# A change to a kernel

A Trainium2 kernel in Tile for eight cores. Each change is traced through the code before it is run; then its result is given, and at the end why.

## The inputs

From the reference program:

~~~python
D_MODEL = 2048
BATCH = 1
SEQ = 256
DEPTH = 1
POOL_WIDTH = D_MODEL // 2
POOL_WINDOWS = (2, 4, 8, 16)
POOL_GROUP = POOL_WIDTH // len(POOL_WINDOWS)
LRU_WIDTH = D_MODEL // 2
LRU_HEADS = 8
LRU_HEAD_DIM = LRU_WIDTH // LRU_HEADS
CONV_WIDTH = 4
LRU_C = 8.0
MIX_WIDTH = POOL_WIDTH + LRU_WIDTH
IN_PROJ_WIDTH = POOL_WIDTH + 2 * LRU_WIDTH
PEER_HEADS = 8
PEER_N_KEYS = 128
PEER_N_EXPERTS = PEER_N_KEYS * PEER_N_KEYS
PEER_D_KEY = 256
PEER_HALF = PEER_D_KEY // 2
PEER_TOPK = 16
PEER_CHUNK = 128
EPS = 1e-6
CHUNK = 64
Q_BLOCK = 128
SB_HEADS = 8
SB_HEAD_DIM = 128
D_SB = SB_HEADS * SB_HEAD_DIM
D_CONV = D_MODEL // 2
CONV_WIDTH_2 = 31
D_FF = 4 * D_MODEL
IN_SPLITS = (D_SB, D_SB, D_SB, D_CONV, D_CONV, D_MODEL, D_MODEL)
D_IN = sum(IN_SPLITS)
_drawn_inputs = setup_float32
def setup_float32(seed=0):
    out = dict(first_inputs(seed))
    for name, value in second_inputs(seed + 1).items():
        if name != "x":
            out[name + "_2"] = value
    return out
def setup_float32(seed=0):
    import zlib
    import numpy as np
    out = dict(_drawn_inputs(seed))
    spreads = {}
    factors = {'pool_b': 3.428,
     'gate_a_b': 22.026,
     'gate_x_b': 21.4,
     'g_pre_mix_2': 3.081,
     'g_conv_ln_2': 46.533,
     'b_conv_ln_2': 44.447,
     'g_post_mix_2': 10.321,
     'g_pre_mlp_2': 32.573,
     'g_post_mlp_2': 62.31,
     'b_in_2': 4.02,
     'b_dw_2': 5.443}
    for name, (base, spread) in spreads.items():
        noise = np.random.default_rng([zlib.crc32(name.encode()), seed]).standard_normal(out[name].shape)
        drawn = base * np.exp(spread * noise) if base else spread * noise
        out[name] = __import__('jax').numpy.asarray(drawn.astype(out[name].dtype))
    for name, factor in factors.items():
        out[name] = (out[name] * factor).astype(out[name].dtype)
    return out
def setup_inputs():
    return {k: jnp.asarray(v).astype(jnp.bfloat16) for k, v in setup_float32(0).items()}
~~~

## The kernel

This version passes the check below.

~~~python
import numpy as np
import ml_dtypes
from concourse import mybir
import concourse.bass as bass
from concourse.kernels.custom_comms import mesh
AX = ("core_a", "core_b", "hbm")
PAIR = ("core_a", "core_b")
RG = [list(range(8))]
ACT = mybir.ActivationFunctionType
ALU = mybir.AluOpType
BF = mybir.dt.bfloat16
F32 = mybir.dt.float32
HF = mybir.dt.float16
U32 = mybir.dt.uint32
D = 2048
S = 256
EPS = 1e-6
def input_shard_spec():
    return {
        "pool_w": (None, PAIR, None, "hbm"),
        "pool_b": (None, PAIR, "hbm"),
        "pool_scale": (None, AX),
        "conv_w": (None, None, AX),
        "conv_b": (None, AX),
        "gate_a_w": (None, AX, None, None),
        "gate_a_b": (None, AX, None),
        "gate_x_w": (None, AX, None, None),
        "gate_x_b": (None, AX, None),
        "lru_lambda": (None, AX),
        "peer_wq": (None, None, AX),
        "peer_keys1": (None, AX, None, None),
        "peer_keys2": (None, AX, None, None),
        "peer_u": (None, AX, None),
        "peer_v": (None, AX, None),
        "w_dw_2": (None, None, AX),
        "b_dw_2": (None, AX),
        "g_conv_ln_2": (None, AX),
        "b_conv_ln_2": (None, AX),
        "w_sb_out_2": (None, None, AX),
        "w_conv_out_2": (None, None, AX),
        "w_o_2": (None, AX, None),
        "w_up_2": (None, None, AX),
        "w_down_2": (None, AX, None),
    }
def _const_pack():
    p = np.arange(128)[:, None]
    f = np.arange(128)[None, :]
    ident = (p == f).astype(np.float32)
    iota = np.broadcast_to(f, (128, 128)).astype(np.float32)
    lt = (p < f).astype(np.float32)
    gt = (p > f).astype(np.float32)
    return np.concatenate([ident, iota, lt, gt], axis=1).astype(ml_dtypes.bfloat16)
def _pool_pack():
    out = np.zeros((8, 256, 256), np.float32)
    s0 = np.arange(256)[:, None]
    s1 = np.arange(256)[None, :]
    for c in range(8):
        w = 2 << (c // 2)
        m = ((s1 - s0) >= 0) & ((s1 - s0) < w)
        out[c] = m / np.minimum(s1 + 1, w) - (s0 == s1)
    return out.astype(np.float16)
def kernel(tc, ins, outs):
    nc = tc.nc
    out = outs[0]
    cpack = nc.inline_tensor(_const_pack(), name="cpack")
    ppack = nc.inline_tensor(_pool_pack(), name="ppack")
    pid = nc.sync.partition_id()
    def bc(ap, dim, n):
        a = ap.unsqueeze(dim)
        shp = list(a.shape)
        shp[dim] = n
        return a.to_broadcast(shp)
    from contextlib import ExitStack
    with ExitStack() as ctx:
        wp = ctx.enter_context(tc.tile_pool(name="wp", bufs=1))
        kp = ctx.enter_context(tc.tile_pool(name="kp", bufs=1))
        xp = ctx.enter_context(tc.tile_pool(name="xp", bufs=2))
        psp = ctx.enter_context(tc.tile_pool(name="psp", bufs=4, space=bass.MemoryType.PSUM))
        pst = ctx.enter_context(tc.tile_pool(name="pst", bufs=3, space=bass.MemoryType.PSUM))
        pss = ctx.enter_context(tc.tile_pool(name="pss", bufs=1, space=bass.MemoryType.PSUM))
        def wu(shape, dt=BF):
            return wp.tile(shape, dt, name="wu", tag="wu", bufs=17)
        def wv2(shape, dt=BF):
            return wp.tile(shape, dt, name="wv", tag="wv", bufs=16)
        def wx(shape, dt=BF):
            return wp.tile(shape, dt, name="wx", tag="wx", bufs=4)
        def b8(shape, dt=BF):
            return kp.tile(shape, dt, name="b8", tag="b8", bufs=6)
        class Arena:
            def __init__(self):
                self.t, self.o = None, 2048
            def __call__(self, shape, dt=F32):
                n = int(np.prod(shape[1:]))
                w = n if dt == F32 else (n + 1) // 2
                if self.o + w > 2048:
                    self.t, self.o = b8([128, 2048], F32), 0
                v = self.t[0:shape[0], self.o:self.o + w]
                self.o += w
                if dt != F32:
                    v = v.bitcast(dt)
                if len(shape) == 3:
                    v = v.rearrange("p (a b) -> p a b", a=shape[1])
                return v
        def kt(shape, dt=BF, name="k"):
            return kp.tile(shape, dt, name=name)
        def mm_ps(shape=(128, 512), dt=F32):
            return psp.tile(list(shape), dt, name="mm", tag="mm")
        def tr_ps(shape, dt=BF):
            return pst.tile(list(shape), dt, name="tr", tag="tr")
        def sm_ps(shape, dt=F32):
            return pss.tile(list(shape), dt, name="sm", tag="sm")
        NOSYNC = mybir.DependencyInfo(mybir.DependencyClass.NoSync, mybir.DependencyReason.DATA)
        SYNC = mybir.DependencyInfo(mybir.DependencyClass.Sync, mybir.DependencyReason.DATA)
        last = {}
        def pin(i):
            e = str(i.ins.engine)
            if e in last:
                tc.add_manual_dep(i.ins, last[e], NOSYNC, reason="order")
            last[e] = i.ins.name
            return i
        def mmul(*a, **k):
            return pin(nc.tensor.matmul(*a, **k))
        def tpose(*a, **k):
            return pin(nc.tensor.transpose(*a, **k))
        def act(*a, **k):
            return pin(nc.scalar.activation(*a, **k))
        def acopy(*a, **k):
            return pin(nc.scalar.copy(*a, **k))
        def table(name):
            pin(nc.scalar.preload_act_table_set(name))
        NLE, EXPT, GELU = "natural_log_exp_and_others", "exp_and_others", "gelu_apprx_tanh_and_others"
        flip = [0]
        def evac(o, i):
            flip[0] ^= 1
            if flip[0]:
                nc.vector.tensor_copy(o, i)
            else:
                acopy(o, i)
        wq_hist = []
        wlim = [1 << 30]
        gate = [None]
        def wdma(o, i):
            ins_ = pin(nc.sync.dma_start(out=o, in_=i))
            n = int(np.prod(o.shape[1:])) * 2
            tot = 0
            for prev, pn in reversed(wq_hist):
                if tot + pn > wlim[0]:
                    tc.add_manual_dep(ins_.ins, prev.ins.name, SYNC, reason="throttle")
                    break
                tot += pn
            if gate[0] is not None:
                tc.add_manual_dep(ins_.ins, gate[0], SYNC, reason="gate")
            wq_hist.append((ins_, n))
            return ins_
        xn = [wx([128, D]) for t in range(2)]
        for t in range(2):
            nc.sync.dma_start(out=xn[t][:], in_=ins["x"][0, t * 128:(t + 1) * 128, :])
        stG = kt([16, 128], name="stG")
        nc.scalar.dma_start(out=stG[:], in_=ins["norm1_g"].rearrange("l (k p) -> (l k) p", p=128))
        table(NLE)
        cst = kt([128, 512], name="cst")
        nc.scalar.dma_start(out=cst[:], in_=cpack[:, :])
        ident = cst[:, 0:128]
        iota = cst[:, 128:256]
        mlt = cst[:, 256:384]
        identh = kt([128, 128], HF, name="identh")
        nc.vector.tensor_copy(identh[:], ident)
        onesb = kt([128, 128], name="onesb")
        nc.vector.memset(onesb[:], 1.0)
        epst = kt([128, 1], F32, name="epst")
        nc.vector.memset(epst[:], EPS)
        stA = kt([22, 128], name="stA")
        row = 0
        def ld(src, n):
            nonlocal row
            nc.gpsimd.dma_start(out=stA[row:row + n, :], in_=src)
            r = row
            row += n
            return r
        r_cw = ld(ins["conv_w"].rearrange("l k p -> (l k) p"), 4)
        r_cb = ld(ins["conv_b"][:, :], 1)
        r_ga = ld(ins["gate_a_b"].rearrange("l g p -> (l g) p"), 1)
        r_gx = ld(ins["gate_x_b"].rearrange("l g p -> (l g) p"), 1)
        r_lm = ld(ins["lru_lambda"][:, :], 1)
        r_pb = ld(ins["pool_b"].rearrange("l g p -> (l g) p"), 1)
        r_psc = ld(ins["pool_scale"][:, :], 1)
        r_bdw = ld(ins["b_dw_2"][:, :], 1)
        r_gln = ld(ins["g_conv_ln_2"][:, :], 1)
        r_bln = ld(ins["b_conv_ln_2"][:, :], 1)
        r_bin = row
        gpid = nc.gpsimd.partition_id()
        ld(ins["b_in_2"][:, 0:5120].rearrange("l (j n) -> (l j) n", n=1024)[:, bass.ds(gpid * 128, 128)], 5)
        for j in range(2):
            ld(ins["b_in_2"][:, bass.ds(gpid * 256 + 5120 + 2048 * j, 256)].rearrange("l (k p) -> (l k) p", p=128), 2)
        gaw = kt([128, 2, 128], name="gaw")
        nc.gpsimd.dma_start(out=gaw[:, 0, :], in_=ins["gate_a_w"][0, 0, :, :])
        nc.gpsimd.dma_start(out=gaw[:, 1, :], in_=ins["gate_x_w"][0, 0, :, :])
        pA = kt([128, 2, 256], HF, name="pA")
        nc.gpsimd.dma_start(out=pA[:], in_=ppack.rearrange("c (t p) s -> p (c t) s", p=128)[:, bass.ds(gpid * 2, 2), :])
        plw = kt([128, 2, 128], name="plw")
        nc.gpsimd.dma_start(out=plw[:], in_=ins["pool_w"].rearrange("l g (t p) j -> p (l g t) j", p=128))
        xo = wx([32, D])
        nc.gpsimd.dma_start(out=xo[:], in_=ins["x"].rearrange("b s d -> (b s) d")[bass.ds(gpid * 32, 32), :])
        stB = kt([127, 128], name="stB")
        for j, nm in enumerate(["norm2_g", "norm_f_g", "g_pre_mix_2", "g_post_mix_2", "g_pre_mlp_2", "g_post_mlp_2"]):
            src = ins[nm]
            src = src.rearrange("(k p) -> k p", p=128) if len(src.shape) == 1 else src.rearrange("l (k p) -> (l k) p", p=128)
            nc.gpsimd.dma_start(out=stB[16 * j:16 * j + 16, :], in_=src)
        nc.gpsimd.dma_start(out=stB[96:127, :], in_=ins["w_dw_2"].rearrange("l k p -> (l k) p"))
        kk = kt([128, 2, 128], name="kk")
        nc.gpsimd.dma_start(out=kk[:, 0, :], in_=ins["peer_keys1"][0, 0, :, :])
        nc.gpsimd.dma_start(out=kk[:, 1, :], in_=ins["peer_keys2"][0, 0, :, :])
        win = [wu([128, 4, 512]) for _ in range(4)]
        wv = ins["w_in"].rearrange("l (k p) n -> p (l k) n", p=128)
        poff = nc.sync.snap((pid // 2) * 256)
        for g in range(4):
            ks = slice(4 * g, 4 * g + 4)
            wdma(win[g][:, :, 256:384], wv[:, ks, bass.ds(pid * 128 + 1024, 128)])
        for g in range(4):
            ks = slice(4 * g, 4 * g + 4)
            wdma(win[g][:, :, 384:512], wv[:, ks, bass.ds(pid * 128 + 2048, 128)])
        for g in range(4):
            ks = slice(4 * g, 4 * g + 4)
            wdma(win[g][:, :, 0:256], wv[:, ks, bass.ds(poff, 256)])
        class Quarters:
            def __init__(self, view, nk):
                self.view, self.nk, self.t = view, nk, {}
            def load(self, c):
                for i in range(self.nk // 2):
                    w = wv2([128, 2, 512])
                    wdma(w[:], self.view[:, 2 * i:2 * i + 2, 512 * c:512 * c + 512])
                    self.t[c, i] = w
            def tile(self, k, d):
                return self.t[d // 4, k // 2][:, k % 2, (d % 4) * 128:(d % 4 + 1) * 128]
        wov = ins["w_out"].rearrange("l (h k p) n -> p (l h) k n", h=2, p=128)
        wout = []
        for c in range(4):
            w = wv2([128, 2, 512])
            wdma(w[:], wov[:, :, bass.ds(pid, 1), 512 * c:512 * c + 512].rearrange("p h k n -> p (h k) n"))
            wout.append(w)
        wlim[0] = 6144
        uraw = []
        for i in range(16):
            if i == 6:
                wqv = ins["peer_wq"].rearrange("l (k p) n -> p (l k) n", p=128)
                wqs = []
                for g in range(2):
                    w = wx([128, 8, 256])
                    wdma(w[:], wqv[:, 8 * g:8 * g + 8, :])
                    wqs.append(w)
            pr = []
            for h in range(2):
                w = wv2([128, 1024])
                wdma(w[:], ins["peer_u"][0, i * 128:(i + 1) * 128, h * 1024:(h + 1) * 1024])
                pr.append(w)
            uraw.append(pr)
        def dcol(pair, d):
            return pair[d // 8][:, (d % 8) * 128:(d % 8 + 1) * 128]
        ones_f = kt([128, 128], F32, name="ones_f")
        nc.vector.memset(ones_f[:], 1.0)
        ones_c = kt([8, 128], F32, name="ones_c")
        nc.vector.memset(ones_c[:], 1.0 / 1024)
        iota8 = kt([128, 128, 8], name="iota8")
        nc.gpsimd.tensor_copy(iota8[:], bc(iota, 2, 8))
        ltri_f = kt([128, 128], F32, name="ltri_f")
        nc.vector.tensor_copy(ltri_f[:], cst[:, 384:512])
        def small_t(st_, n, name):
            pv = kt([128, n], F32, name=name)
            ps = tr_ps([128, n])
            tpose(ps[:], st_[:], ident[0:n, 0:n])
            nc.vector.tensor_copy(pv[:], ps[:])
            return pv
        pvG = small_t(stG, 16, "pvG")
        zT = b8([128, 16, S], HF)
        rss = []
        for t in range(2):
            junk = b8([128, D])
            ssq = xp.tile([128, 1], F32, name="ssq")
            act(junk[:], xn[t][:], ACT.Square, accum_out=ssq[:])
            ms = xp.tile([128, 1], F32, name="ms0")
            act(ms[:], ssq[:], ACT.Ln, bias=epst[:], scale=1.0 / D)
            rs = xp.tile([128, 1], F32, name="rs0")
            act(rs[:], ms[:], ACT.Exp, scale=-0.5)
            rss.append(rs)
        for t in range(2):
            zn = b8([128, D], HF)
            nc.vector.tensor_scalar(zn[:], xn[t][:], rss[t][:], None, ALU.mult)
            tk = slice(t * 128, (t + 1) * 128)
            for g in range(2):
                ps = tr_ps([128, 8, 128], HF)
                for k in range(8):
                    c = 8 * g + k
                    tpose(ps[:, k, :], zn[:, c * 128:(c + 1) * 128], identh[:])
                n = 4 if g else 8
                nc.vector.tensor_tensor(zT[:, 8 * g:8 * g + n, tk], ps[:, 0:n, :], bc(pvG[:, 8 * g:8 * g + n], 2, 128), ALU.mult)
                for k in range(n, 8):
                    act(zT[:, 8 * g + k, tk], ps[:, k, :], ACT.Copy, scale=pvG[:, 8 * g + k:8 * g + k + 1])
        uT = []
        def load_uT(n):
            for _ in range(n):
                i = len(uT)
                w = wu([128, 16, 128])
                for g in range(2):
                    ps = tr_ps([128, 8, 128])
                    for k in range(8):
                        tpose(ps[:, k, :], dcol(uraw[i], 8 * g + k), ident)
                    (acopy if uT_act[0] else evac)(w[:, 8 * g:8 * g + 8, :], ps[:])
                uT.append(w)
        uT_act = [False]
        ar = Arena()
        xlp = ar([128, S + 4])
        nc.vector.memset(xlp[:, 0:3], 0.0)
        ps_x = mm_ps([128, S])
        for k in range(16):
            mmul(ps_x[:], win[k // 4][:, k % 4, 256:384], zT[:, k, :], start=(k == 0), stop=(k == 15))
        acopy(xlp[:, 3:S + 3], ps_x[:])
        pvA = small_t(stA, 22, "pvA")
        def pa(r):
            return pvA[:, r:r + 1]
        lam = pa(r_lm)
        sc = kt([128, 8], F32, name="sc")
        act(sc[:, 0:1], lam, ACT.Abs)
        act(sc[:, 1:2], sc[:, 0:1], ACT.Exp, scale=-1.0)
        act(sc[:, 2:3], sc[:, 1:2], ACT.Ln, bias=1.0)
        table(EXPT)
        nc.vector.tensor_scalar(sc[:, 3:4], lam, 0.0, None, ALU.min)
        nc.vector.tensor_tensor(sc[:, 4:5], sc[:, 3:4], sc[:, 2:3], ALU.subtract)
        nc.vector.tensor_scalar(sc[:, 5:6], sc[:, 4:5], 8.0, None, ALU.mult)
        c8 = sc[:, 5:6]
        nc8 = kt([128, 1], F32, name="nc8")
        nc.vector.tensor_scalar(nc8[:], c8, -1.0, None, ALU.mult)
        hb = kt([128, 2], F32, name="hb")
        nc.vector.tensor_scalar(hb[:], pvA[:, r_ga:r_ga + 2], 0.5, None, ALU.mult)
        xc = ar([128, S])
        nc.vector.tensor_scalar(xc[:], xlp[:, 0:S], pa(r_cw), pa(r_cb), ALU.mult, ALU.add)
        for j in range(1, 4):
            nc.vector.scalar_tensor_tensor(xc[:], xlp[:, j:j + S], pa(r_cw + j), xc[:], ALU.mult, ALU.add)
        xcb = ar([128, S], HF)
        nc.vector.tensor_copy(xcb[:], xc[:])
        ps_g = mm_ps([128, S])
        for k in range(16):
            mmul(ps_g[:], win[k // 4][:, k % 4, 384:512], zT[:, k, :], start=(k == 0), stop=(k == 15))
        gl = ar([128, S])
        acopy(gl[:], ps_g[:])
        g2 = ar([128, S])
        act(g2[:], ps_g[:], ACT.Square)
        nc.vector.tensor_scalar(g2[:], g2[:], 0.044715, 1.0, ALU.mult, ALU.add)
        nc.vector.tensor_tensor(g2[:], g2[:], gl[:], ALU.mult)
        uN = ar([128, 2, 256], HF)
        def pool_proj(t):
            ps = mm_ps([128, 256])
            for k in range(16):
                mmul(ps[:], zT[:, k, t * 128:(t + 1) * 128], win[k // 4][:, k % 4, 0:256], start=(k == 0), stop=(k == 15))
            return ps
        ps0 = pool_proj(0)
        gt_ = []
        for h in range(2):
            ps = mm_ps([128, S])
            mmul(ps[:], gaw[:, h, :], xcb[:], start=True, stop=True)
            th = ar([128, S])
            act(th[:], ps[:], ACT.Tanh, bias=hb[:, h:h + 1], scale=0.5)
            nc.vector.tensor_scalar(th[:], th[:], 0.5, 0.5, ALU.mult, ALU.add)
            gt_.append(th)
        nc.vector.tensor_copy(uN[:, 0, :], ps0[:])
        act(g2[:], g2[:], ACT.Tanh, scale=0.7978845608028654)
        nc.vector.scalar_tensor_tensor(g2[:], g2[:], 1.0, gl[:], ALU.add, ALU.mult)
        av = ar([128, S])
        act(av[:], gt_[0][:], ACT.Exp, scale=c8)
        tv = ar([128, S])
        act(tv[:], gt_[0][:], ACT.Tanh, scale=nc8[:])
        table(NLE)
        a2 = ar([128, S])
        nc.vector.tensor_tensor(a2[:], av[:], av[:], ALU.mult)
        nc.vector.scalar_tensor_tensor(a2[:], a2[:], 1.0, tv[:], ALU.add, ALU.mult)
        nc.vector.tensor_scalar(a2[:], a2[:], 1e-18, None, ALU.max)
        ps1 = pool_proj(1)
        nc.vector.tensor_copy(uN[:, 1, :], ps1[:])
        act(a2[:], a2[:], ACT.Ln)
        act(a2[:], a2[:], ACT.Exp, scale=0.5)
        bv = ar([128, S])
        nc.vector.tensor_tensor(bv[:], gt_[1][:], xc[:], ALU.mult)
        nc.vector.tensor_tensor(bv[:], bv[:], a2[:], ALU.mult)
        hv = ar([128, S])
        nc.vector.tensor_tensor_scan(hv[:], av[:], bv[:], 0.0, ALU.mult, ALU.add)
        yT = ar([128, 2, S], HF)
        nc.vector.scalar_tensor_tensor(yT[:, 1, :], hv[:], 0.5, g2[:], ALU.mult, ALU.mult)
        dT = ar([128, 2, S], HF)
        for c in range(2):
            ps = mm_ps([128, S])
            for t in range(2):
                mmul(ps[:], uN[:, t, c * 128:(c + 1) * 128], pA[:, t, :], start=(t == 0), stop=(t == 1))
            acopy(dT[:, c, :], ps[:])
        load_uT(2)
        ps = mm_ps([128, S])
        for c in range(2):
            mmul(ps[:], plw[:, c, :], dT[:, c, :], start=(c == 0), stop=(c == 1))
        nc.vector.tensor_scalar(yT[:, 0, :], ps[:], pa(r_pb), pa(r_psc), ALU.add, ALU.mult)
        CH = ((0, 6), (6, 12), (12, 16))
        def partial_rs(lhs, rhs, nk, dt_, idm, post, between=None):
            pt = b8([128, 4096], dt_)
            rv = b8([128, 4096], dt_)
            def part(t, c):
                return t[:, 256 * CH[c][0]:256 * CH[c][1]].rearrange("p (s f) -> p s f", s=8)
            def finish(c):
                d0, d1 = CH[c]
                if between is not None:
                    between(c)
                acc = mm_ps([128, 32 * (d1 - d0)])
                for r in range(8):
                    mmul(acc[:], idm, part(rv, c)[:, r, :], start=(r == 0), stop=(r == 7))
                flush()
                post(c, acc[:].rearrange("p (k t) -> p k t", t=32))
            last_c = len(CH) - 1
            with tc.collective(replica_groups=RG, shared_outs=[rv[:]], sems=len(CH)) as cc:
                for c, (d0, d1) in enumerate(CH):
                    for d in range(d0, d1, 2):
                        ps = mm_ps([128, 2, 256])
                        for j in range(2):
                            for k in range(nk):
                                mmul(ps[:, j, :], lhs(k, d + j), rhs(k), start=(k == 0), stop=(k == nk - 1))
                        for j in range(2):
                            o = (d - d0 + j) * 32
                            evac(part(pt, c)[:, :, o:o + 32], ps[:, j, :].rearrange("p (s t) -> p s t", s=8))
                    inc = cc.remote_dma_broadcast_einops(part(rv, c), part(pt, c), remote_sem=cc.sems[c], rearrange="R p S f -> S p R f")
                    cc.wait_inc(cc.sems[c], inc, acquire=[part(rv, c)])
                    if nk > 2 and 1 <= c:
                        finish(c - 1)
                gate[0] = cc.last_trigger.ins.name
            for c in range(last_c if nk > 2 else 0, last_c + 1):
                finish(c)
            flush()
        todo = []
        def flush():
            for f in todo:
                f()
            todo.clear()
        pvB = xT = kT = None
        def late_params():
            nonlocal pvB, xT, kT
            pvB = small_t(stB, 127, "pvB")
            xT = kt([128, 16, 32], name="xT")
            ps = tr_ps([128, 16, 32])
            for k in range(16):
                tpose(ps[:, k, :], xo[:, k * 128:(k + 1) * 128], ident[0:32, 0:32])
            acopy(xT[:], ps[:])
            kT = kt([128, 2, 128], F32, name="kT")
            ps = tr_ps([128, 2, 128])
            for h in range(2):
                tpose(ps[:, h, :], kk[:, h, :], ident)
            acopy(kT[:], ps[:])
        def n512(name, dt=F32, bufs=1):
            return xp.tile([128, 16, 32], dt, name=name, tag=name, bufs=bufs)
        def n32(name):
            return xp.tile([128, 32], F32, name=name, tag=name)
        class Stats:
            def __init__(self, n):
                self.ps = [(sm_ps if j == 0 else mm_ps)([128, 32])[:] for j in range(n)]
            def sq(self, j, c, src):
                act(self.put(j, c, src.shape[1]), src, ACT.Square)
            def put(self, j, c, n):
                q = xp.tile([128, 6, 32], BF, name="sq", tag="sq", bufs=8)
                def run():
                    for k in range(n):
                        mmul(self.ps[j], onesb[:], q[:, k, :], start=(c == 0 and k == 0), stop=(c == -1 and k == n - 1))
                todo.append(run)
                return q[:, 0:n, :]
        def rsqrt(src, name):
            l = n32("lnr")
            act(l[:], src, ACT.Ln, bias=epst[:], scale=1.0 / D)
            r = n32(name)
            act(r[:], l[:], ACT.Exp, scale=-0.5)
            return r
        def hc(t, c):
            return t[:, 8 * c:8 * c + 8, :]
        def cc_(t, c):
            return t[:, CH[c][0]:CH[c][1], :]
        def st_c(c):
            return -1 if c == len(CH) - 1 else c
        def mul_bc(o, a, r):
            nc.vector.tensor_tensor(o, a, bc(r[:], 1, 8), ALU.mult)
        def gvec(j, c):
            return bc(pvB[:, 16 * j + CH[c][0]:16 * j + CH[c][1]], 2, 32)
        def gather(fill):
            al = b8([128, 2, 8, 8, 32], HF)
            zp = kp.tile([128, 2, 8, 32], HF, name="zpre", tag="zpre")
            with tc.collective(replica_groups=RG, shared_outs=[al[:]], sems=2) as cc:
                for c in range(2):
                    fill(c, zp[:, c])
                    inc = cc.remote_dma_broadcast_einops(
                        al[:, c].rearrange("p r k t -> p r (k t)"), zp[:, c].rearrange("p k t -> p (k t)"),
                        remote_sem=cc.sems[c], repeat="R p f -> S p R f")
                    cc.wait_inc(cc.sems[c], inc, acquire=[al[:, c]])
                gate[0] = cc.last_trigger.ins.name
            return lambda k: al[:, k // 8, :, k % 8, :]
        def v3(ap):
            return ap.rearrange("p (r t) -> p r t", r=8)
        def mm16(outs_, lhs, z):
            for hh in range(2):
                for o, l in zip(outs_, lhs):
                    for k in range(8 * hh, 8 * hh + 8):
                        mmul(v3(o), l(k), z(k), start=(k == 0), stop=(k == 15))
        h1 = kt([128, 16, 32], F32, name="h1")
        hg = n512("hg")
        st = Stats(1)
        def post1(c, acc):
            nc.vector.tensor_tensor(cc_(h1, c), cc_(xT, c), acc, ALU.add)
            st.sq(0, st_c(c), cc_(h1, c))
            nc.vector.tensor_tensor(cc_(hg, c), cc_(h1, c), gvec(0, c), ALU.mult)
        partial_rs(lambda k, d: wout[d // 4][:, k, (d % 4) * 128:(d % 4 + 1) * 128], lambda k: yT[:, k, :], 2, HF, identh[:], post1,
                   lambda c: late_params() if c == 0 else load_uT(1))
        rs = rsqrt(st.ps[0], "ra")
        table(GELU)
        z2a = gather(lambda c, o: mul_bc(o, hc(hg, c), rs))
        load_uT(3)
        uT_act[0] = True
        wlim[0] = 8192
        vwl = Quarters(ins["peer_v"][0].rearrange("(k p) n -> p k n", p=128), 16)
        vwl.load(0)
        vwl.load(1)
        aSt = b8([128, 16, S])
        nU = [0]
        def expert_act(n):
            for _ in range(n):
                i = nU[0]
                ps = mm_ps([128, S])
                mm16([ps[:]], [lambda k: uT[i][:, k, :]], z2a)
                act(aSt[:, i, :], ps[:], ACT.Gelu_apprx_tanh)
                nU[0] += 1
                if len(uT) < 16:
                    load_uT(1)
        qT = kt([128, 2, S], F32, name="qT")
        ps_q = [mm_ps([128, S]) for _ in range(2)]
        mm16([p[:] for p in ps_q], [lambda k, h=h: wqs[k // 8][:, k % 8, h * 128:(h + 1) * 128] for h in range(2)], z2a)
        acopy(qT[:, 0, :], ps_q[0][:])
        nc.vector.tensor_copy(qT[:, 1, :], ps_q[1][:])
        ss = []
        for t in range(2):
            ps = mm_ps([128, 2, 128])
            for h in range(2):
                mmul(ps[:, h, :], qT[:, h, t * 128:(t + 1) * 128], kT[:, h, :], start=True, stop=True)
            s = xp.tile([128, 2, 128], F32, name="s")
            acopy(s[:], ps[:])
            ss.append(s)
        Ls = sm_ps([16, 3, S], BF)
        iota16 = iota[:, 0:16]
        for t in range(2):
            s = ss[t]
            V = xp.tile([128, 2, 16], F32, name="V")
            I = xp.tile([128, 2, 16], U32, name="I")
            s2 = xp.tile([128, 2, 128], F32, name="s2", bufs=1)
            for h in range(2):
                nc.vector.max(V[:, h, 0:8], s[:, h, :])
                nc.vector.max_index(I[:, h, 0:8], V[:, h, 0:8], s[:, h, :])
                nc.vector.match_replace(s2[:, h, :], V[:, h, 0:8], s[:, h, :], -3.0e38)
                nc.vector.max(V[:, h, 8:16], s2[:, h, :])
                nc.vector.max_index(I[:, h, 8:16], V[:, h, 8:16], s2[:, h, :])
            If = xp.tile([128, 2, 16], BF, name="If")
            nc.vector.tensor_copy(If[:], I[:])
            cand = xp.tile([128, 16, 16], F32, name="cand")
            nc.vector.tensor_tensor(cand[:], bc(V[:, 0, :], 2, 16), bc(V[:, 1, :], 1, 16), ALU.add)
            cf = cand[:].rearrange("p a b -> p (a b)")
            T = xp.tile([128, 16], F32, name="T")
            P = xp.tile([128, 16], U32, name="P")
            c2 = xp.tile([128, 256], F32, name="c2", bufs=1)
            nc.vector.max(T[:, 0:8], cf)
            nc.vector.max_index(P[:, 0:8], T[:, 0:8], cf)
            nc.vector.match_replace(c2[:], T[:, 0:8], cf, -3.0e38)
            nc.vector.max(T[:, 8:16], c2[:])
            nc.vector.max_index(P[:, 8:16], T[:, 8:16], c2[:])
            expert_act(1 if t else 2)
            dd = xp.tile([128, 16], F32, name="dd")
            nc.vector.tensor_scalar(dd[:], T[:], T[:, 0:1], None, ALU.subtract)
            ee = xp.tile([128, 16], F32, name="ee")
            act(dd[:], dd[:], ACT.Tanh, scale=0.5)
            ab = xp.tile([128, 2, 16], U32, name="ab")
            nc.vector.tensor_scalar(ab[:, 0, :], P[:], 4, None, ALU.logical_shift_right)
            nc.vector.tensor_scalar(ab[:, 1, :], P[:], 15, None, ALU.bitwise_and)
            abf = xp.tile([128, 2, 16], BF, name="abf")
            nc.vector.tensor_copy(abf[:], ab[:])
            L = xp.tile([128, 3, 16], BF, name="L")
            for h in range(2):
                eq = xp.tile([128, 16, 16], BF, name="eq")
                nc.vector.tensor_tensor(eq[:], bc(abf[:, h, :], 2, 16), bc(iota16, 1, 16), ALU.is_equal)
                nc.vector.tensor_tensor(eq[:], eq[:], bc(If[:, h, :], 1, 16), ALU.mult)
                with nc.allow_low_precision("small integers"):
                    nc.vector.tensor_reduce(L[:, h, :], eq[:], mybir.AxisListType.X, ALU.add)
            nc.vector.tensor_scalar(ee[:], dd[:], -1.0, 1.0, ALU.mult, ALU.add)
            nc.vector.reciprocal(ee[:], ee[:])
            nc.vector.scalar_tensor_tensor(ee[:], dd[:], 1.0, ee[:], ALU.add, ALU.mult)
            se = xp.tile([128, 1], F32, name="se")
            nc.vector.tensor_reduce(se[:], ee[:], mybir.AxisListType.X, ALU.add)
            nc.vector.reciprocal(se[:], se[:])
            nc.vector.tensor_scalar(L[:, 2, :], ee[:], se[:], None, ALU.mult)
            expert_act(1)
            for c in range(3):
                tpose(Ls[:, c, t * 128:(t + 1) * 128], L[:, c, :], ident)
        Lp = kt([16, 8, 3, 32], name="Lp")
        for c in range(3):
            nc.vector.tensor_copy(Lp[:, :, c, :], Ls[:, c, :].rearrange("p (s t) -> p s t", s=8))
        Lr = kt([128, 3, 32], name="Lr")
        Gs = b8([128, 8, 16, 32])
        Gr = b8([128, 8, 16, 32])
        with tc.collective(replica_groups=RG, shared_outs=[Lr[:], Gr[:]], sems=2) as cc:
            inc = cc.remote_dma_broadcast_einops(
                Lr[:].rearrange("p c t -> p (c t)"), Lp[:].rearrange("p s c t -> p s (c t)"),
                remote_sem=cc.sems[0], rearrange="R k S f -> S (R k) f")
            cc.wait_inc(cc.sems[0], inc, acquire=[Lr[:]])
            expert_act(1)
            for b in range(4):
                tb = slice(8 * b, 8 * b + 8)
                oo = wx([128, 2, 128, 8])
                o1, o2 = oo[:, 0], oo[:, 1]
                nc.vector.tensor_tensor(o1, iota8[:], bc(Lr[:, 0, tb], 1, 128), ALU.is_equal)
                nc.vector.tensor_tensor(o1, o1, bc(Lr[:, 2, tb], 1, 128), ALU.mult)
                nc.vector.tensor_tensor(o2, iota8[:], bc(Lr[:, 1, tb], 1, 128), ALU.is_equal)
                expert_act(1)
                for g in range(2):
                    ps = tr_ps([128, 4, 128], F32)
                    for j in range(4):
                        mmul(ps[:, j, :], o2[:, :, 4 * g + j], o1[:, :, 4 * g + j], start=True, stop=True)
                    t0 = 8 * b + 4 * g
                    evac(Gs[:].rearrange("p s i t -> p (s i) t")[:, :, t0:t0 + 4], ps[:].rearrange("p t i -> p i t"))
            inc = cc.remote_dma_broadcast_einops(
                Gr[:].rearrange("p r i t -> p r (i t)"), Gs[:].rearrange("p s i t -> p s (i t)"),
                remote_sem=cc.sems[1], rearrange="R p S f -> S p R f")
            cc.wait_inc(cc.sems[1], inc, acquire=[Gr[:]])
        expert_act(16 - nU[0])
        w2 = []
        w2v = ins["w_in_2"].rearrange("l (k p) n -> p (l k) n", p=128)
        for base in (3072, 4096, 0, 1024, 2048):
            w = wu([128, 16, 128])
            for g in range(4):
                wdma(w[:, 4 * g:4 * g + 4, :], w2v[:, 4 * g:4 * g + 4, bass.ds(pid * 128 + base, 128)])
            w2.append(w)
        w2g = []
        for base in (5120, 7168):
            for g in range(2):
                w = wu([128, 8, 256])
                wdma(w[:], w2v[:, 8 * g:8 * g + 8, bass.ds(pid * 256 + base, 256)])
                w2g.append(w)
        wso = []
        for nm in ("w_sb_out_2", "w_conv_out_2"):
            w = wu([128, 8, 256])
            wdma(w[:], ins[nm].rearrange("l (k p) n -> p (l k) n", p=128))
            wso.append(w)
        vwl.load(2)
        wo = []
        for h in range(2):
            w = wu([128, D])
            wdma(w[:], ins["w_o_2"][0, h * 128:(h + 1) * 128, :])
            wo.append(w)
        vwl.load(3)
        wup = []
        wuv = ins["w_up_2"].rearrange("l (k p) n -> p (l k) n", p=128)
        def load_wup(n):
            for g in range(len(wup), len(wup) + n):
                w = wu([128, 2, 1024])
                wdma(w[:], wuv[:, 2 * g:2 * g + 2, :])
                wup.append(w)
        load_wup(4)
        for i in range(16):
            nc.vector.tensor_tensor(v3(aSt[:, i, :]), v3(aSt[:, i, :]), Gr[:, :, i, :], ALU.mult)
        table(NLE)
        dgs = [wx([128, 16, 128]) for _ in range(2)]
        for j in range(31):
            nc.vector.tensor_scalar(dgs[j // 16][:, j % 16, :], ident, pvB[:, 96 + j:97 + j], None, ALU.mult)
        hf = n512("hf")
        hg2 = n512("hg")
        st2 = Stats(2)
        def post2(c, acc):
            nc.vector.tensor_tensor(cc_(h1, c), cc_(h1, c), acc, ALU.add)
            st2.sq(0, st_c(c), cc_(h1, c))
            nc.vector.tensor_tensor(cc_(hf, c), cc_(h1, c), gvec(1, c), ALU.mult)
            st2.sq(1, st_c(c), cc_(hf, c))
            nc.vector.tensor_tensor(cc_(hg2, c), cc_(hf, c), gvec(2, c), ALU.mult)
        partial_rs(vwl.tile, lambda k: aSt[:, k, :], 16, BF, ident, post2)
        l2 = n32("lnr")
        act(l2[:], st2.ps[0], ACT.Ln, bias=epst[:], scale=1.0 / D)
        rr = kt([128, 32], F32, name="rr")
        act(rr[:], l2[:], ACT.Exp, scale=-1.0)
        ra2 = n32("ra")
        act(ra2[:], l2[:], ACT.Exp, scale=-0.5)
        nc.vector.tensor_tensor(rr[:], rr[:], st2.ps[1], ALU.mult)
        rb = rsqrt(rr[:], "rb")
        nc.vector.tensor_tensor(rb[:], rb[:], ra2[:], ALU.mult)
        z3 = gather(lambda c, o: mul_bc(o, hc(hg2, c), rb))
        table(EXPT)
        x2 = kt([128, 16, 32], F32, name="x2")
        xg = h1
        for c in range(2):
            mul_bc(hc(x2, c), hc(hf, c), ra2)
            nc.vector.tensor_tensor(hc(xg, c), hc(x2, c), bc(pvB[:, 64 + 8 * c:72 + 8 * c], 2, 32), ALU.mult)
        load_wup(4)
        def w2l(j):
            return lambda k: w2[j][:, k, :]
        b_in = [pa(r_bin + 3), pa(r_bin + 4), pa(r_bin + 0), pa(r_bin + 1), pa(r_bin + 2)]
        hb2 = kt([128, 5], F32, name="hb2")
        nc.vector.tensor_scalar(hb2[:, 0:1], pa(r_bin + 4), 0.5, None, ALU.mult)
        nc.vector.tensor_scalar(hb2[:, 1:5], pvA[:, r_bin + 5:r_bin + 9], 0.5, None, ALU.mult)
        ar = Arena()
        up_ = ar([128, 32 + S], BF)
        nc.vector.memset(up_[:, 0:30], 0.0)
        ps_a, ps_b = mm_ps([128, S]), mm_ps([128, S])
        mm16([ps_a[:], ps_b[:]], [w2l(0), w2l(1)], z3)
        sg = xp.tile([128, S], F32, name="sg", bufs=1)
        act(sg[:], ps_b[:], ACT.Tanh, bias=hb2[:, 0:1], scale=0.5)
        table(NLE)
        nc.vector.tensor_scalar(sg[:], sg[:], 0.5, 0.5, ALU.mult, ALU.add)
        nc.vector.scalar_tensor_tensor(up_[:, 30:30 + S], ps_a[:], b_in[0], sg[:], ALU.add, ALU.mult)
        qkv = ar([128, 3, S], BF)
        def proj_qkv(j):
            ps = mm_ps([128, S])
            mm16([ps[:]], [w2l(2 + j)], z3)
            nc.vector.tensor_scalar(qkv[:, j, :], ps[:], b_in[2 + j], None, ALU.add)
        sgt = ar([128, 4, S])
        def proj_gate(j):
            ps = tr_ps([128, S], F32)
            mm16([ps[:]], [lambda k: w2g[2 * (j // 2) + k // 8][:, k % 8, (j % 2) * 128:(j % 2 + 1) * 128]], z3)
            return ps
        proj_qkv(0)
        psc = mm_ps([128, S])
        for j in range(31):
            mmul(psc[:], dgs[j // 16][:, j % 16, :], up_[:, j:j + S], start=(j == 0), stop=(j == 30))
        uc = ar([128, 2, S])
        nc.vector.tensor_scalar(uc[:, 0, :], psc[:], pa(r_bdw), None, ALU.add)
        act(uc[:, 1, :], psc[:], ACT.Square, bias=pa(r_bdw))
        proj_qkv(1)
        pst_ = mm_ps([128, 512])
        mmul(pst_[:], ones_f[:], uc[:].rearrange("p a s -> p (a s)"), start=True, stop=True)
        st1 = ar([1, 512])
        nc.vector.tensor_copy(st1[:], pst_[0:1, :])
        sta = kt([8, 512], F32, name="sta")
        oua = b8([128, 2, 8, S])
        with tc.collective(replica_groups=RG, shared_outs=[sta[:], oua[:]], sems=3) as cc:
            inc = cc.remote_dma_broadcast_einops(sta[:], st1[:], remote_sem=cc.sems[0], repeat="R p f -> S (R p) f")
            cc.wait_inc(cc.sems[0], inc, acquire=[sta[:]])
            scale = 1.0 / float(np.sqrt(128.0))
            psz = mm_ps([128, 384])
            mmul(psz[:, 0:256], qkv[:, 1, 0:128], qkv[:, 0, :], start=True, stop=True)
            mmul(psz[:, 256:384], qkv[:, 1, 128:256], qkv[:, 0, 128:256], start=True, stop=True)
            za = ar([128, 384])
            lz = ar([128, 384])
            l1 = ar([128, 384])
            ls = ar([128, 384])
            act(za[:], psz[:], ACT.Abs, scale=scale)
            act(lz[:], za[:], ACT.Exp, scale=-1.0)
            act(lz[:], lz[:], ACT.Ln, bias=1.0)
            nc.vector.tensor_scalar(l1[:], psz[:], -scale, 0.0, ALU.mult, ALU.min)
            nc.vector.tensor_tensor(l1[:], l1[:], lz[:], ALU.subtract)
            for o in (0, 256):
                nc.vector.tensor_tensor(l1[:, o:o + 128], l1[:, o:o + 128], mlt, ALU.mult)
            nc.vector.tensor_scalar(ls[:], psz[:], scale, 0.0, ALU.mult, ALU.min)
            nc.vector.tensor_tensor(ls[:], ls[:], lz[:], ALU.subtract)
            proj_qkv(2)
            psl = mm_ps([128, 512])
            mmul(psl[:], ones_c[:], sta[:], start=True, stop=True)
            psf = mm_ps([128, 384])
            mmul(psf[:, 0:128], ltri_f[:], l1[:, 0:128], start=True, stop=True)
            mmul(psf[:, 128:256], ltri_f[:], l1[:, 128:256], start=True, stop=False)
            mmul(psf[:, 128:256], ones_f[:], l1[:, 256:384], start=False, stop=True)
            mmul(psf[:, 256:384], ltri_f[:], l1[:, 256:384], start=True, stop=True)
            var = ar([128, S])
            act(var[:], psl[:, 0:S], ACT.Square)
            nc.vector.tensor_tensor(var[:], psl[:, S:], var[:], ALU.subtract)
            nc.vector.tensor_scalar(var[:], var[:], 0.0, EPS, ALU.max, ALU.add)
            act(var[:], var[:], ACT.Ln)
            act(var[:], var[:], ACT.Exp, scale=-0.5)
            mu = ar([128, S])
            nc.vector.tensor_tensor(mu[:], uc[:, 0, :], psl[:, 0:S], ALU.subtract)
            nc.vector.tensor_tensor(mu[:], mu[:], var[:], ALU.mult)
            nc.vector.tensor_scalar(mu[:], mu[:], pa(r_gln), pa(r_bln), ALU.mult, ALU.add)
            nc.vector.tensor_tensor(ls[:], ls[:], psf[:], ALU.add)
            aT = ar([128, 384], BF)
            act(aT[:], ls[:], ACT.Exp)
            for o in (0, 256):
                nc.vector.tensor_tensor(aT[:, o:o + 128], aT[:, o:o + 128], mlt, ALU.mult)
            nc.vector.tensor_scalar(var[:], mu[:], -44.0, None, ALU.max)
            act(var[:], var[:], ACT.Exp, scale=-1.0)
            act(var[:], var[:], ACT.Ln, bias=1.0)
            act(var[:], var[:], ACT.Exp, scale=-1.0)
            table(EXPT)
            uU = kt([128, S], name="uU")
            nc.vector.tensor_tensor(uU[:], mu[:], var[:], ALU.mult)
            pg0 = proj_gate(0)
            vN = ar([128, 2, 128], BF)
            ps = tr_ps([128, 2, 128])
            for t in range(2):
                tpose(ps[:, t, :], qkv[:, 2, t * 128:(t + 1) * 128], ident)
            nc.vector.tensor_copy(vN[:], ps[:])
            pso = mm_ps([128, S])
            mmul(pso[:, 0:128], vN[:, 0, :], aT[:, 0:128], start=True, stop=True)
            mmul(pso[:, 128:256], vN[:, 0, :], aT[:, 128:256], start=True, stop=False)
            mmul(pso[:, 128:256], vN[:, 1, :], aT[:, 256:384], start=False, stop=True)
            oT = kt([128, S], name="oT")
            nc.vector.tensor_copy(oT[:], pso[:])
            inc = cc.remote_dma_broadcast_einops(oua[:, 0], oT[:], remote_sem=cc.sems[1], repeat="R p f -> S p R f")
            cc.wait_inc(cc.sems[1], inc, acquire=[oua[:, 0]])
            inc = cc.remote_dma_broadcast_einops(oua[:, 1], uU[:], remote_sem=cc.sems[2], repeat="R p f -> S p R f")
            cc.wait_inc(cc.sems[2], inc, acquire=[oua[:, 1]])
        for j in range(4):
            pg = proj_gate(j) if j else pg0
            act(sgt[:, j, :], pg[:], ACT.Tanh, bias=hb2[:, 1 + j:2 + j], scale=0.5)
            nc.vector.tensor_scalar(sgt[:, j, :], sgt[:, j, :], 0.5, 0.5, ALU.mult, ALU.add)
        table(NLE)
        mT = ar([128, 2, S], BF)
        for a in range(2):
            for c in range(2):
                ps = mm_ps([128, S])
                for k in range(8):
                    mmul(ps[:], wso[a][:, k, c * 128:(c + 1) * 128], oua[:, a, k, :], start=(k == 0), stop=(k == 7))
                m = sgt[:, 2 * a + c, :]
                nc.vector.tensor_tensor(m, m, ps[:], ALU.mult)
        for c in range(2):
            nc.vector.tensor_tensor(mT[:, c, :], sgt[:, c, :], sgt[:, 2 + c, :], ALU.add)
        hf3 = n512("hf")
        hg3 = n512("hg")
        st3 = Stats(3)
        def post3(c, acc):
            st3.sq(0, st_c(c), acc)
            nc.vector.tensor_tensor(cc_(hf3, c), acc, gvec(3, c), ALU.mult)
            st3.sq(1, st_c(c), cc_(hf3, c))
            q = st3.put(2, st_c(c), CH[c][1] - CH[c][0])
            nc.vector.tensor_tensor(q, cc_(hf3, c), cc_(x2, c), ALU.mult)
            nc.vector.tensor_tensor(cc_(hg3, c), cc_(hf3, c), gvec(4, c), ALU.mult)
        partial_rs(lambda k, d: wo[k][:, d * 128:(d + 1) * 128], lambda k: mT[:, k, :], 2, BF, ident, post3)
        ra3 = rsqrt(st3.ps[0], "ra")
        s4 = n32("s4")
        nc.vector.tensor_tensor(s4[:], ra3[:], st3.ps[1], ALU.mult)
        nc.vector.scalar_tensor_tensor(s4[:], st3.ps[2], 2.0, s4[:], ALU.mult, ALU.add)
        nc.vector.tensor_tensor(s4[:], s4[:], ra3[:], ALU.mult)
        nc.vector.tensor_tensor(s4[:], s4[:], rr[:], ALU.add)
        nc.vector.tensor_scalar(s4[:], s4[:], 0.0, None, ALU.max)
        rb3 = rsqrt(s4[:], "rb")
        for c in range(2):
            mul_bc(hc(hg3, c), hc(hg3, c), ra3)
            nc.vector.tensor_tensor(hc(hg3, c), hc(hg3, c), hc(xg, c), ALU.add)
        z4 = gather(lambda c, o: mul_bc(o, hc(hg3, c), rb3))
        for c in range(2):
            mul_bc(hc(hf3, c), hc(hf3, c), ra3)
            nc.vector.tensor_tensor(hc(x2, c), hc(hf3, c), hc(x2, c), ALU.add)
        wdl = Quarters(ins["w_down_2"][0].rearrange("(k p) n -> p k n", p=128), 8)
        for c in range(4):
            wdl.load(c)
        fT = b8([128, 8, S])
        for f2 in range(0, 8, 2):
            pf = [mm_ps([128, S]) for _ in range(2)]
            mm16([p[:] for p in pf], [lambda k, f=f: wup[k // 2][:, k % 2, f * 128:(f + 1) * 128] for f in (f2, f2 + 1)], z4)
            for j in range(2):
                rl = xp.tile([128, S], F32, name="rl")
                act(rl[:], pf[j][:], ACT.Relu)
                nc.vector.tensor_tensor(fT[:, f2 + j, :], rl[:], pf[j][:], ALU.mult)
        hf4 = n512("hf")
        st4 = Stats(1)
        def post4(c, acc):
            st4.sq(0, st_c(c), acc)
            nc.vector.tensor_tensor(cc_(hf4, c), acc, gvec(5, c), ALU.mult)
        partial_rs(wdl.tile, lambda k: fT[:, k, :], 8, BF, ident, post4)
        ra4 = rsqrt(st4.ps[0], "ra")
        fa = b8([128, 2, 8, 256])
        fin = wx([128, 2, 256])
        ov = out.rearrange("b (r t) (c k f) -> c k t (b r) f", t=32, c=2, k=4)
        with tc.collective(replica_groups=RG, shared_outs=[fa[:]], sems=2) as cc:
            for c in range(2):
                mul_bc(hc(hf4, c), hc(hf4, c), ra4)
                xog = xp.tile([128, 2, 4, 32], BF, name="xog")
                nc.vector.tensor_tensor(xog[:].rearrange("p g k t -> p k g t"), hc(hf4, c).rearrange("p (k g) t -> p k g t", g=2),
                                        hc(x2, c).rearrange("p (k g) t -> p k g t", g=2), ALU.add)
                ps = tr_ps([128, 2, 128])
                for g in range(2):
                    tpose(ps[:, g, :], xog[:, g, :, :].rearrange("p k t -> p (k t)"), ident)
                nc.vector.tensor_copy(fin[:, c, :], ps[:].rearrange("p g d -> p (g d)"))
                inc = cc.remote_dma_broadcast_einops(fa[:, c], fin[:, c, :], remote_sem=cc.sems[c], repeat="R p f -> S p R f")
                cc.wait_inc(cc.sems[c], inc, acquire=[fa[:, c]])
        for c in range(2):
            for k in range(4):
                (nc.sync if k % 2 == 0 else nc.scalar).dma_start(out=ov[c, k], in_=fa[32 * k:32 * k + 32, c, :, :])
~~~

## The check

Each version is built for the chip and then run in the instruction-level simulator with its race detector on. The run must end, and the outputs must be finite and agree with the reference within bounds. A version can fail by a data race, a semaphore race, a deadlock, NaN or inf, wrong values, a read of memory that it has not written, or a refusal by the build. The simulator fills memory that was never written with NaN and refuses most reads of bytes that still belong to an earlier tile. Tile gives a tile its slot at its first write; tiles of one tag take their slots in the order in which the code first writes them, while other ready work may be reordered; a deadlock over slots is found when the kernel is built. The race detector takes semaphore waits and drains, with what follows from them, as order. Queue order serves between TensorE's matmuls and transposes, except in the row-tile case below; on another engine it does not order a compute instruction's write after an earlier compute instruction's read, whatever the distance. It also counts as data races, when nothing orders them, two engines on one PSUM bank and 32-partition quadrant, reads included; two matmuls from different row tiles of one tiling mode into one bank and quadrant; and two Pool instructions in which different Q7 cores both read or both write the same 16 partitions, the cores being counted from each operand's start partition. A wait on an engine's compute instruction covers its earlier compute instructions. Most reads of SBUF or PSUM bytes last written under another tensor's name are refused, padding included.

## Change 1, to the kernel above

~~~diff
--- before.py
+++ after.py
@@ -225,11 +225,13 @@
         class Quarters:
             def __init__(self, view, nk):
                 self.view, self.nk, self.t = view, nk, {}
+            def load1(self, c, i):
+                w = wv2([128, 2, 512])
+                wdma(w[:], self.view[:, 2 * i:2 * i + 2, 512 * c:512 * c + 512])
+                self.t[c, i] = w
             def load(self, c):
                 for i in range(self.nk // 2):
-                    w = wv2([128, 2, 512])
-                    wdma(w[:], self.view[:, 2 * i:2 * i + 2, 512 * c:512 * c + 512])
-                    self.t[c, i] = w
+                    self.load1(c, i)
             def tile(self, k, d):
                 return self.t[d // 4, k // 2][:, k % 2, (d % 4) * 128:(d % 4 + 1) * 128]
         wov = ins["w_out"].rearrange("l (h k p) n -> p (l h) k n", h=2, p=128)
@@ -515,8 +517,48 @@
         uT_act[0] = True
         wlim[0] = 8192
         vwl = Quarters(ins["peer_v"][0].rearrange("(k p) n -> p k n", p=128), 16)
-        vwl.load(0)
-        vwl.load(1)
+        w2v = ins["w_in_2"].rearrange("l (k p) n -> p (l k) n", p=128)
+        w2, w2g, wso, wo, wup = [], [], [], [], []
+        def load_w2():
+            i = len(w2) + len(w2g)
+            if i < 5:
+                w = wu([128, 16, 128])
+                for g in range(4):
+                    wdma(w[:, 4 * g:4 * g + 4, :], w2v[:, 4 * g:4 * g + 4, bass.ds(pid * 128 + (3072, 4096, 0, 1024, 2048)[i], 128)])
+                w2.append(w)
+            else:
+                g, base = (i - 5) % 2, (5120, 7168)[(i - 5) // 2]
+                w = wu([128, 8, 256])
+                wdma(w[:], w2v[:, 8 * g:8 * g + 8, bass.ds(pid * 256 + base, 256)])
+                w2g.append(w)
+        wuv = ins["w_up_2"].rearrange("l (k p) n -> p (l k) n", p=128)
+        def load_wup(n):
+            for g in range(len(wup), len(wup) + n):
+                w = wu([128, 2, 1024])
+                wdma(w[:], wuv[:, 2 * g:2 * g + 2, :])
+                wup.append(w)
+        vq = [(c, i) for c in range(2) for i in range(8)]
+        for c, i in vq[:4]:
+            vwl.load1(c, i)
+        load_w2()
+        wlim[0] = 6144
+        for j in range(6):
+            for c, i in vq[4 + 2 * j:6 + 2 * j]:
+                vwl.load1(c, i)
+            load_w2()
+        load_w2()
+        load_w2()
+        for nm in ("w_sb_out_2", "w_conv_out_2"):
+            w = wu([128, 8, 256])
+            wdma(w[:], ins[nm].rearrange("l (k p) n -> p (l k) n", p=128))
+            wso.append(w)
+        for h in range(2):
+            w = wu([128, D])
+            wdma(w[:], ins["w_o_2"][0, h * 128:(h + 1) * 128, :])
+            wo.append(w)
+        load_wup(4)
+        vwl.load(2)
+        vwl.load(3)
         aSt = b8([128, 16, S])
         nU = [0]
         def expert_act(n):
@@ -625,42 +667,6 @@
                 remote_sem=cc.sems[1], rearrange="R p S f -> S p R f")
             cc.wait_inc(cc.sems[1], inc, acquire=[Gr[:]])
         expert_act(16 - nU[0])
-        w2 = []
-        w2v = ins["w_in_2"].rearrange("l (k p) n -> p (l k) n", p=128)
-        for base in (3072, 4096, 0, 1024, 2048):
-            w = wu([128, 16, 128])
-            for g in range(4):
-                wdma(w[:, 4 * g:4 * g + 4, :], w2v[:, 4 * g:4 * g + 4, bass.ds(pid * 128 + base, 128)])
-            w2.append(w)
-        w2g = []
-        for base in (5120, 7168):
-            for g in range(2):
-                w = wu([128, 8, 256])
-                wdma(w[:], w2v[:, 8 * g:8 * g + 8, bass.ds(pid * 256 + base, 256)])
-                w2g.append(w)
-        wso = []
-        for nm in ("w_sb_out_2", "w_conv_out_2"):
-            w = wu([128, 8, 256])
-            wdma(w[:], ins[nm].rearrange("l (k p) n -> p (l k) n", p=128))
-            wso.append(w)
-        vwl.load(2)
-        wo = []
-        for h in range(2):
-            w = wu([128, D])
-            wdma(w[:], ins["w_o_2"][0, h * 128:(h + 1) * 128, :])
-            wo.append(w)
-        vwl.load(3)
-        wup = []
-        wuv = ins["w_up_2"].rearrange("l (k p) n -> p (l k) n", p=128)
-        def load_wup(n):
-            for g in range(len(wup), len(wup) + n):
-                w = wu([128, 2, 1024])
-                wdma(w[:], wuv[:, 2 * g:2 * g + 2, :])
-                wup.append(w)
-        load_wup(4)
-        for i in range(16):
-            nc.vector.tensor_tensor(v3(aSt[:, i, :]), v3(aSt[:, i, :]), Gr[:, :, i, :], ALU.mult)
-        table(NLE)
         dgs = [wx([128, 16, 128]) for _ in range(2)]
         for j in range(31):
             nc.vector.tensor_scalar(dgs[j // 16][:, j % 16, :], ident, pvB[:, 96 + j:97 + j], None, ALU.mult)
~~~

### Trace

1. The diff, hunk by hunk.
- Hunk 1: `Quarters.load` now calls a new `load1(c, i)`, which makes one `wv2([128, 2, 512])` tile and one `wdma`. Tag `wv`, 16 slots.
- Hunk 2: after `uT_act[0] = True`, the loads of `w2`, `w2g`, `wso`, `wo` and four `wup` (tag `wu`, 17 slots) and of all four `vwl` columns (tag `wv`) are written before `expert_act` is defined. `wlim` becomes 8192, then 6144.
- Hunk 3: those loads, except the first two `vwl` columns, go from their place after `expert_act(16 - nU[0])`. The 16-trip multiply of `aSt` by `Gr` and a `table(NLE)` go as well.

2. Hunk 1, same work as before? `load(c)` runs `self.load1(c, i)` for `i` in `range(nk // 2)`: 8 trips for `vwl`, 4 for `wdl`. Tile shape, view slice and key `self.t[c, i]` are unchanged. It closes.

3. Hunk 2, indices of `load_w2`. `i = len(w2) + len(w2g)`. Calls 0 to 4 take bases 3072, 4096, 0, 1024, 2048. Call 5 gives `g=0`, base 5120; call 6 `g=1`, 5120; call 7 `g=0`, 7168; call 8 `g=1`, 7168. There are 1 + 6 + 2 = 9 calls, so 5 `w2` and 4 `w2g`, the old order. `vq[:4]` and six pairs from `vq[4 + 2 * j:6 + 2 * j]` cover 4 + 12 = 16 entries. Every tile is loaded with the right content, and `wuv`/`load_wup` are defined before the later `load_wup(4)`. Closed.

4. Tag `wu`, first writes in code order. `win` makes 4 tiles (numbers 0-3). For `uT`: `load_uT(2)` after `dT`; in the first `partial_rs`, `between` runs `late_params` for c = 0 and `load_uT(1)` for c = 1 and 2; then `load_uT(3)`. That is 7, so `uT[0..6]` are numbers 4-10.
Next come the moved loads: 5 `w2`, 4 `w2g`, 2 `wso`, 2 `wo`, 4 `wup`, or 17 tiles, numbers 11-27. Only then does `expert_act` call `load_uT(1)`, under `if len(uT) < 16`, so `uT[7..15]` are numbers 28-36. The remaining four `wup` are 37-40.

5. Can number 28, `uT[7]`, get a slot? There are 17 slots.
- Numbers 0-16 fill them: 4 `win`, 7 `uT`, and 6 moved tiles (`w2[0..4]`, `w2g[0]`).
- Numbers 17-20 (`w2g[1..3]`, `wso[0]`) take the slots of `win`, whose readers `ps_x`, `ps_g` and `pool_proj` are all before.
- Numbers 21-27 (`wso[1]`, `wo[0..1]`, `wup[0..3]`) take the slots of `uT[0..6]`, each free after its own expert's `mm16`.
- At that point all 17 slots hold the 17 moved tiles. Number 28 needs one of them released.

6. When is the first moved tile released? The readers of `w2[0]` and `w2[1]` are `mm16([ps_a[:], ps_b[:]], [w2l(0), w2l(1)], z3)`; `w2g` is read in `proj_gate` with `z3`, `wso` after that, `wo` in the third `partial_rs`, `wup` with `z4`. So nothing is released before `z3`. `z3` is the gather after `partial_rs(vwl.tile, lambda k: aSt[:, k, :], 16, BF, ident, post2)`, which reads `aSt[:, k, :]` for k up to 15. `aSt[:, 7, :]` is written by `act(aSt[:, i, :], ps[:], ACT.Gelu_apprx_tanh)` from `uT[7]`. So `uT[7]` waits for a slot whose release waits for `uT[7]`. That is a closed cycle with no dependence on timing.

7. Could the scheduler let `uT[7]` go ahead of the moved loads? Tiles of one tag are first written in code order, so `uT[7]`'s evacuation may not overtake number 27's `wdma`. The only way out would be a free eighteenth slot, and `wu` has `bufs=17`. In the old text the same 17 tiles came after `expert_act(16 - nU[0])`, so all 16 `uT` came first and released their slots in turn as their experts ran. The cycle is new.

8. Tag `wv`, for a possibly earlier jam. Numbers 0-3 are `wout`, 4-35 are `uraw`, 36-51 the first `vwl` tiles, 52-67 columns 2 and 3. With `uraw[0..6]` consumed by `uT[0..6]`, numbers 0-17 are free and 18-33 live; `uraw[15]` (34, 35) needs `uraw[7]` released.
Are the transposes for `uT[7]` themselves blocked? They write `tr_ps`, which has 3 buffers, so both halves of `uraw[7]` can be transposed before `uT[7]` has a slot; `uraw[15]` can then load. One more `tr` buffer serves the first half of `uraw[8]`, freeing number 20 for `vwl` tile (0, 0).
The second half of `uraw[8]` needs a `tr` buffer, and these wait on evacuation into `uT[7]`. Then `vwl` tile (0, 1) has no slot. The `wdma` calls pass through `pin`, which orders the Sync queue, and the first `load_w2()` comes after four `load1` calls. So `w2[0]` sits behind a `vwl` load that waits for `uT[7]`, whose first write must follow `w2[0]`'s. The lock therefore already occurs at the first four `vwl` loads, before the count of step 5 is reached.

9. A correction to step 5: its filling of the slots up to number 27 is not reached, because step 8 stops at number 11. The conclusion is unchanged, since both cycles run through `uT[7]`; if the `wv` jam were relieved, step 6's cycle would remain.

10. Moved `vwl.load(2)` and `vwl.load(3)`: their slots come from `vwl` columns 0 and 1, read in the second `partial_rs`. They now precede no other `wv` tile needed by the experts, and no `wu` load needed before that point is written after them. No additional cycle comes from them.

11. Hunk 3, removed multiply. Its lines were `nc.vector.tensor_tensor(v3(aSt[:, i, :]), v3(aSt[:, i, :]), Gr[:, :, i, :], ALU.mult)`. No added line restores it. `aSt` would go into the second `partial_rs` as the bare GELU of all expert activations, without the routing weights, and `Gr` would be received and never read. A run would give wrong values. This is certain too, but needs a kernel that builds.

12. Removed `table(NLE)`: `rsqrt` and `Square` follow with `Ln` and `Exp`. The Trainium skill's ScalarE page says the back end puts a load before every activation that needs one, so a missing preload alone costs time only. It adds no fault ahead of the others.

13. Ranking. The slot cycle over `wu` and `wv` at `uT[7]` is certain on every schedule and is found when the kernel is built. The missing gating multiply would give wrong values, but only in a kernel that runs. The forecast is a deadlock at build, with the wrong values hidden behind it.

Verdict before the run: it deadlocks (chance of passing: 2 in 100).

### Result

The version deadlocked.

~~~text
concourse.bass_interp.DeadlockException: Deadlock detected!
Tile tr_1039 (needed by I-1040, InstMatmult from kernel.py::124) is waiting for a slot of tag 'tr' (without tag= or offset=, a tile's tag is its name) of pool 'pst' (bufs=3); all of that tag's slots are held by tr_1000, tr_1029, tr_990.
Tile wv_786 (needed by I-787, InstDMACopy from kernel.py::143) is waiting for a slot of tag 'wv' (without tag= or offset=, a tile's tag is its name) of pool 'wp' (bufs=16); all of that tag's slots are held by wv_227, wv_229, wv_231, wv_233, wv_235, wv_237, wv_239, wv_241, wv_243, wv_245, wv_247, wv_249, wv_251, wv_253, wv_255, wv_784.
If the tiles on a line above must be live at the same time, raise bufs= for their tag or give some of them another tag.
Core 0, ins I-789, InstDMACopy from kernel.py::143 deadlocked waiting for instruction I-787, InstDMACopy from kernel.py::143 to start in instruction I-789
Core 0, ins I-791, InstDMACopy from kernel.py::143 deadlocked waiting for instruction I-789, InstDMACopy from kernel.py::143 to start in instruction I-791
Core 0, ins I-798, InstDMACopy from kernel.py::143 deadlocked waiting for instruction I-796, InstDMACopy from kernels/tile
~~~

## Trying a fix

Step 8: the 15 `wv` tiles up to `wv_255` are `uraw`, `wv_784` is `vwl` (0, 0), and `wv_786`, needed by I-787, is (0, 1). `tr_1039` waits on evacuation into `uT[7]`. All `uT` must precede `w2[0]`; step 11's multiply must return.

~~~diff
--- before.py
+++ after.py
@@ -514,5 +514,5 @@
         table(GELU)
         z2a = gather(lambda c, o: mul_bc(o, hc(hg, c), rs))
-        load_uT(3)
+        load_uT(12)
         uT_act[0] = True
         wlim[0] = 8192
@@ -668,4 +668,7 @@
             cc.wait_inc(cc.sems[1], inc, acquire=[Gr[:]])
         expert_act(16 - nU[0])
+        for i in range(16):
+            nc.vector.tensor_tensor(v3(aSt[:, i, :]), v3(aSt[:, i, :]), Gr[:, :, i, :], ALU.mult)
+        table(NLE)
         dgs = [wx([128, 16, 128]) for _ in range(2)]
         for j in range(31):
~~~

2 + 1 + 1 + 12 makes 16 `uT`, which fit the 17 `wu` slots once `win` is released, and their transposes free all `uraw` before `vwl` needs the slots. The 17 moved tiles take the spare slot and the 16 that the experts release, so no expert waits for them. The multiply restores the routing weights. The risk is an unforeseen queue dependency, since all transposes now precede the query projection; the slot counts make a pass likely. Chance of passing: 88 in 100.

The patched version passed the check.

The pass confirms that writing all 16 `uT` before the moved loads leaves no deadlock; the patched version was not run on a chip. The patch cures the fault, but the transposes of nine `uT` tiles no longer interleave with the experts. "All `uT` must precede `w2[0]`" is false: the four loads before it need only `uraw[8]` and `uraw[9]`. The moved loads could instead be interleaved with the `load_uT(1)` calls in `expert_act`, as long as the slot counts hold. No run tested the restored multiply and `table(NLE)` alone.

## Why change 1 failed

What decides is the stated rule that tiles of one tag are first written in code order, together with `pin`, which keeps the order of the `wdma` calls on Sync. The `wu` link rests on that rule, since the message does not show it. Before the change the first two `vwl` columns stood ahead of the experts too, but no `w2` load stood behind them and ahead of `uT[7]`, so the experts could go on writing `uT`.

On a chip. The build stops while the instructions are being ordered, so no program exists and nothing reaches a chip.

The trace in hindsight. Step 8 decided it, and its account of the `wv` and `tr` slots holds.

Step 7 errs in "The only way out would be a free eighteenth slot". That slot would be no way out: `w2[0]`, number 11, is already stuck behind the second `vwl` load, so `uT[7]` still could not be written. Step 9 corrects step 5's filling, but leaves this claim standing.

Step 5 also errs in letting numbers 21-27 take the slots of all of `uT[0..6]`. `pin` puts expert 2's matmuls behind the transposes of `uT[8]`, whose second half waits for `uT[7]`, so only `uT[0]` and `uT[1]` can be released. Even without the `wv` jam the `wu` loads would stop at number 23, `wo[1]`.

Step 6's 17-slot cycle is a further deadlock behind these (not run alone). The patched version removes them all, as no `uT` follows a moved tile there.

Step 11's missing `aSt` by `Gr` multiply was also hidden by the build stop (not run). The patched version restores it, with `table(NLE)`, after `expert_act(16 - nU[0])`.

To carry over. When prefetch loads move ahead of a loop that still writes tiles of the same tag, number each tag's first writes against `bufs`. Then follow the pinned DMA queue through every other tag that the loop must release, since the ring may close across tags before any single count is exceeded.
